# A change to a kernel

A Trainium2 kernel in raw Bass. Each change is traced through the code before it is run; then its result is given, and at the end why.

## The inputs

From the reference program:

~~~python
D_MODEL = 1024
BATCH = 1
SEQ = 256
DEPTH = 2
N_META = 16
CHUNK = 128
PAD = CHUNK
ROPE_THETA = 10000.0
EPS = 1e-6
LB_FLOOR = 1e-30
RET_HEADS = 4
RET_DK = 128
RET_DV = 256
HG_HEADS = 8
HG_DK = 128
HG_DV = 128
DA_HEADS = 8
DA_DH = 64
DA_DV = 2 * DA_DH
N_BRANCH = 3
BRANCH_WIDTH = 1024
D_FF = 2816
CONV_W = 3
Q_BLOCK = 128
MASK_VALUE = -1e30
RET_QK_W = RET_HEADS * RET_DK
RET_V_W = RET_HEADS * RET_DV
HG_K_W = HG_HEADS * HG_DK
HG_V_W = HG_HEADS * HG_DV
DA_QK_W = DA_HEADS * 2 * DA_DH
DA_V_W = DA_HEADS * DA_DV
IN_SPLITS = (RET_QK_W, RET_QK_W, RET_V_W, RET_V_W, HG_K_W, HG_K_W, HG_V_W, HG_V_W, DA_QK_W, DA_QK_W, DA_V_W, N_BRANCH * D_MODEL)
IN_WIDTH = sum(IN_SPLITS)
F32 = jnp.float32
N_EVEN = (DEPTH + 1) // 2
N_ODD = DEPTH // 2
MEM_LEN = 256
NORM_EPS = 1e-6
MLA_HEADS = 8
MLA_NOPE = 64
MLA_ROPE = 32
MLA_QK = MLA_NOPE + MLA_ROPE
MLA_V = 64
MLA_Q_RANK = 384
MLA_KV_RANK = 256
ROPE_BASE = 10000.0
RW_HEADS = 8
RW_HEAD = 64
RW_DIM = RW_HEADS * RW_HEAD
def setup_inputs(seed=0):
    out = dict(first_inputs(seed))
    for name, value in second_inputs(seed + 1).items():
        if name != "x":
            out[name + "_2"] = value
    return out
def setup_inputs(seed=0):
    import zlib
    import numpy as np
    out = dict(_drawn_inputs(seed))
    spreads = {}
    factors = {'da_subln_g': 2.749,
     'ffn_conv_b': 3.36,
     'mla_q_norm_2': 6.647,
     'mla_kv_norm_2': 3.754,
     'mla_q_hnorm_2': 7.172,
     'mla_k_hnorm_2': 7.194,
     'rw_a0_2': 2.961,
     'rw_ln_b_2': 6.118,
     'ssm_conv_b_2': 3.108,
     'xa_norm_x_2': 7.274,
     'xa_norm_mem_2': 5.133,
     'xa_q_hnorm_2': 8.0,
     'xa_k_hnorm_2': 6.944}
    for name, (base, spread) in spreads.items():
        noise = np.random.default_rng([zlib.crc32(name.encode()), seed]).standard_normal(out[name].shape)
        drawn = base * np.exp(spread * noise) if base else spread * noise
        out[name] = __import__('jax').numpy.asarray(drawn.astype(out[name].dtype))
    for name, factor in factors.items():
        out[name] = (out[name] * factor).astype(out[name].dtype)
    return out
~~~

## The kernel

This version passes the check below. Parts that the changes do not touch are left out, as marked.

~~~python
import math
from contextlib import ExitStack
import numpy as np
import concourse.bass as bass
from concourse import mybir
F32 = mybir.dt.float32
F32R = mybir.dt.float32r
I32 = mybir.dt.int32
U8 = mybir.dt.uint8
ALU = mybir.AluOpType
ACT = mybir.ActivationFunctionType
X = mybir.AxisListType.X
P = 128
NT = 272
NM = 16
PW = 25300
NS = 256
MLT, ADD, SUB, MAX, MIN = ALU.mult, ALU.add, ALU.subtract, ALU.max, ALU.min
TOK = [(0, 16), (16, 128), (144, 128)]
def vec_plan():
    names = []
    for li in range(2):
        names += [(f"nm{li}", 8), (f"nf{li}", 8), (f"cw{li}", 132), (f"cb{li}", 44), (f"sg{li}", 1)]
    names += [("hlb0", 8), ("hlb1", 8), ("nfin", 8), ("evn", 8), ("qn", 3), ("kvn", 2), ("qh", 1), ("kh", 1),
              ("mu", 14), ("w0", 4), ("a0", 4), ("kk", 4), ("ka", 4), ("rk", 4), ("lng", 4), ("lnb", 4),
              ("odn", 8), ("scw", 96), ("scb", 24), ("sdt", 1), ("sal", 1), ("sd", 16), ("sgn", 16)]
    for i in range(2):
        names += [(f"xn{i}", 8), (f"xm{i}", 8), (f"xq{i}", 1), (f"xk{i}", 1), (f"fn{i}", 8)]
    at, plan = 0, {}
    for n, w in names:
        plan[n] = (at, w)
        at += w
    return plan, at
CONSTS = [("ident", 128), ("ones", 128), ("bones", 128), ("p1", 128), ("p2", 128), ("p3", 128), ("neg", 128),
          ("c1", NT), ("s1", NT), ("c2", NT), ("s2", NT), ("dm", 4 * NT), ("inv3", 1)]
MASKS = 17
def const_plan():
    at, plan = 0, {}
    for n, w in CONSTS:
        plan[n] = (at, w)
        at += w
    return plan, at
class Queue:
    def __init__(self, name, sem, chain):
        self.name, self.sem, self.chain, self.n, self.items = name, sem, chain, 0, []
    def __call__(self, fn, *waits, inc=True):
        w = [x for x in flat(waits)]
        if self.chain and self.n:
            w.append((self.sem, self.n))
        self.items.append((w, fn, self.sem if inc else None, 1))
        if inc:
            self.n += 1
        return (self.sem, self.n)
    @property
    def t(self):
        return (self.sem, self.n)
    def dma(self, out, in_, sem, *waits):
        self.items.append((list(flat(waits)), lambda e: e.dma_start(out, in_), sem, 16))
    def emit(self, eng):
        seen = {}
        for waits, fn, sem, by in self.items:
            for s, v in waits:
                if v > seen.get(id(s), 0):
                    eng.wait_ge(s, v)
                    seen[id(s)] = v
            ins = fn(eng)
            if sem is not None:
                ins.then_inc(sem, by)
def flat(x):
    for y in x:
        if y is None:
            continue
        if isinstance(y, list):
            yield from flat(y)
        else:
            yield y
def bc(ap, n):
    return ap.unsqueeze(len(ap.shape)).broadcast_to(list(ap.shape) + [n])
def build(nc, A, out_ap):
    plan = []
    with ExitStack() as ctx:
        _build(nc, A, out_ap, ctx, "l_", None, plan)
    with ExitStack() as ctx:
        _build(nc, A, out_ap, ctx, "", plan, [])
def _build(nc, A, out_ap, ctx, tag, blocks, seen_blocks):
    def sb(name, shape, dt=F32):
        return ctx.enter_context(nc.sbuf_tensor(tag + name, shape, dt))
    def sem(name):
        return ctx.enter_context(nc.semaphore(tag + name))
    PE = Queue("tensor", sem("s_pe"), False)
    V = Queue("vector", sem("s_v"), True)
    S = Queue("scalar", sem("s_a"), True)
    G = Queue("gpsimd", sem("s_g"), True)
    SY = Queue("sync", sem("s_sy"), False)
    NRAW, NHL = 2, 4
    raw = [sb(f"raw{i}", [P, 2048]) for i in range(NRAW)]
    rsem = [sem(f"s_raw{i}") for i in range(NRAW)]
    WH = [sb(f"wh{i}", [P, 1024], F32R) for i in range(NHL)]
    WL = [sb(f"wl{i}", [P, 1024], F32R) for i in range(NHL)]
    XH, XL = sb("xh", [P, 8, NT], F32R), sb("xl", [P, 8, NT], F32R)
    h = sb("h", [P, 8, NT])
    plan, nv = vec_plan()
    vec = sb("vec", [P, nv])
    cplan, ncst = const_plan()
    cst = sb("cst", [P, ncst])
    msk = sb("msk", [P, MASKS, P], U8)
    sm = sb("sm", [P, 64])
    TB = sb("tb", [P, 2, NT])
    lam_in = TB[:, :, :].rearrange("p a b -> p (a b)")[:, 0:512]
    rs = sb("rs", [P, 2, NT])
    BX = SQ = sb("bx", [P, 4, NT])
    RSb = sb("rsb", [P, 2 * 656])
    PB = sb("pbuf", [P, 2, 2 * NT])
    lbt = sb("lbt", [P, 6, 8])
    with nc.sbuf_tensor(tag + "pool", [P, PW], F32) as POOL:
        pass
    with nc.sbuf_tensor(tag + "hidh", [P, 22, NT], F32R) as HIDH, nc.sbuf_tensor(tag + "hidl", [P, 22, NT], F32R) as HIDL:
        pass
    with nc.sbuf_tensor(tag + "below", [P, 8192], F32), nc.sbuf_tensor(tag + "x2h", [P, 8, NS], F32R) as X2H, \
            nc.sbuf_tensor(tag + "x2l", [P, 8, NS], F32R) as X2L:
        pass
    def pv(at, shape, parts=P):
        n = int(np.prod(shape))
        assert at + n <= PW, (at, shape)
        v = POOL[0:parts, at:at + n]
        if len(shape) == 2:
            v = v.rearrange("p (a b) -> p a b", b=shape[1])
        if len(shape) == 3:
            v = v.rearrange("p (a b c) -> p a b c", b=shape[1], c=shape[2])
        return v
    banks = [ctx.enter_context(nc.psum_tensor(f"{tag}pb{i}", [P, 512], F32)) for i in range(8)]
    bfree = [None] * 8
    pnext = [0]
    def C(n, a=0, b=None):
        at, w = cplan[n]
        return cst[:, at + a:at + (w if b is None else b)]
    def vc(n, j=0, rows=(0, P)):
        at, w = plan[n]
        return vec[rows[0]:rows[1], at + j:at + j + 1]
    ident = C("ident")
    s_in = sem("s_in")
    nin = [0]
    def load(dst, src):
        S.dma(dst, src, s_in)
        nin[0] += 16
    load(h[:, :, :], A["h0"].rearrange("p (k t) -> p k t", t=NT))
    load(vec[:, :], A["vecs"])
    load(cst[:, :], A["consts"])
    load(POOL[:, 2200:2200 + MASKS * P], A["masks"])
    load(lam_in, A["lam"].broadcast_to([P, 512]))
    IN = (s_in, nin[0])
    EPS6, EPSL = sm[:, 60:61], sm[:, 61:62]
    V(lambda e: e.memset(sm[:, :], 0.0))
    V(lambda e: e.memset(EPS6, 1e-6))
    V(lambda e: e.memset(EPSL, 64e-5))
    ONE = sm[:, 62:63]
    V(lambda e: e.memset(ONE, 1.0))
    V(lambda e: e.tensor_copy(msk[:, :, :], POOL[:, 2200:2200 + MASKS * P].rearrange("p (a b) -> p a b", b=P)), IN)
    rsfree = [None, None]
    bxfree = sqfree = [None] * 4
    tbfree = [None, None]
    def mm(out, l, r, a, z, *w, inc=None):
        return PE(lambda e: e.matmul(out, lhsT=l, rhs=r, start=a, stop=z, skip_group_check=True),
                  *w, inc=z if inc is None else inc)
    def tr(out, i, idn, *w, inc=True):
        return PE(lambda e: e.transpose(out, i, idn), *w, inc=inc)
    spent = [0.0]
    def width(o):
        n_ = 1
        for x in o.shape[1:]:
            n_ *= x
        return n_
    def cost(Q, o, times=1):
        spent[0] += (0.25 + width(o) / 1200) if Q is S else (0.13 + times * width(o) / 960)
    table = [None]
    def tables(f):
        if f in (ACT.Exp, ACT.Ln):
            if table[0] != "ln_exp":
                S.items.append(([], lambda e: e.preload_act_table_set("natural_log_exp_and_others"), None, 0))
                table[0] = "ln_exp"
        elif f in (ACT.Sigmoid, ACT.Sin):
            table[0] = "other"
    def tt(Q, o, a, b, op, *w):
        cost(Q, o)
        return Q(lambda e: e.tensor_tensor(o, a, b, op), *w)
    def ts(Q, o, a, s1, op0, s2=None, op1=None, *w):
        cost(Q, o)
        if op1 is None:
            return Q(lambda e: e.tensor_scalar(o, a, s1, None, op0), *w)
        return Q(lambda e: e.tensor_scalar(o, a, s1, s2, op0, op1), *w)
    def stt(o, a, s, b, op0, op1, *w):
        cost(V, o)
        return V(lambda e: e.scalar_tensor_tensor(out=o, in0=a, scalar=s, in1=b, op0=op0, op1=op1), *w)
    def act(o, i, f, *w, scale=1.0, bias=0.0, acc=None):
        tables(f)
        cost(S, o)
        if acc is None:
            return S(lambda e: e.activation(o, i, f, bias=bias, scale=scale), *w)
        return S(lambda e: e.activation(o, i, f, bias=bias, scale=scale, accum_out=acc), *w)
    def cp(Q, o, i, *w):
        cost(Q, o)
        if Q is S:
            return S(lambda e: e.activation(o, i, ACT.Copy), *w)
        return Q(lambda e: e.tensor_copy(o, i), *w)
    def rcp(o, i, *w):
        cost(V, o, 6)
        return V(lambda e: e.reciprocal(o, i), *w)
    def sigm(o, i, *w, scale=1.0):
        if scale < 0:
            t = ts(V, o, i, 44.0, MIN, None, None, *w)
        else:
            t = ts(V, o, i, -44.0, MAX, None, None, *w)
        act(o, o, ACT.Exp, t, scale=-scale)
        act(o, o, ACT.Ln, bias=ONE[0:o.shape[0]])
        return act(o, o, ACT.Exp, scale=-1.0)
    def rsqrt_mean(dst, src, n, eps, *w):
        act(dst, src, ACT.Ln, *w, scale=1.0 / n, bias=eps)
        return act(dst, dst, ACT.Exp, scale=-0.5)
    class Norm:
        def __init__(self, src, n, kt=8):
            self.src, self.n, self.kt, self.done, self.pending = src, n, kt, 0, []
        def push(self, k, w):
            sq = SQ[:, k % 4, 0:self.n]
            t = act(sq, self.src[:, k, :], ACT.Square, w, sqfree[k % 4])
            self.pending.append((k, sq, t))
        def sum(self, keep=0):
            while len(self.pending) > keep:
                k, sq, t = self.pending.pop(0)
                m = mm(banks[7][:, 0:self.n], C("ones"), sq, self.done == 0, self.done == self.kt - 1,
                       t, bfree[7] if self.done == 0 else None, inc=True)
                sqfree[k % 4] = m
                self.done += 1
                self.last = m
        def finish(self, dst, gname, w=None):
# ... lines 235 to 240 left out
            for k in range(self.kt):
                x = BX[:, k % 4, 0:n_]
                q = stt(x, self.src[:, k, :], vc(gname, k), rs[:, 0, 0:n_], MLT, MLT, t, bxfree[k % 4])
                rsfree[0] = q
                out.append(split_x(k, x, n_, q, w))
# ... lines 246 to 248 left out
    def split_x(k, x, n_, *w, to=None):
        flush_x()
        hi, lo = to or (XH, XL)
        tok = []
        a = act(hi[:, k, 0:n_], x, ACT.Copy, *w)
        late.append((tok, lo[:, k, 0:n_], x, hi[:, k, 0:n_].bitcast(F32), a))
        return tok
    late = []
    def flush_x():
        while late:
            tok, lo, x, hi, a = late.pop(0)
            tok.append(tt(V, lo, x, hi, SUB, a))
    def split_all(src, n_, *w):
        kt, out = src.shape[1], []
        hk = kt // 2
        acts = []
        for k in range(0, kt, hk):
            acts.append(act(XH[:, k:k + hk, 0:n_], src[:, k:k + hk, :], ACT.Copy, *w))
        for i, k in enumerate(range(0, kt, hk)):
            out += [tt(V, XL[:, k:k + hk, 0:n_], src[:, k:k + hk, :], XH[:, k:k + hk, 0:n_].bitcast(F32), SUB, acts[i])] * hk
        return out
    def norm_now(src, n_, dst, gname, w):
        nm = Norm(src, n_)
        for k in range(8):
            nm.push(k, w)
            nm.sum(1)
        return nm.finish(dst, gname, w)
# ... lines 276 to 282 left out
    def send(bi):
        src, kn, cn = blocks[bi]
        i = bi % NRAW
        w_ = parted[last_piece[bi - NRAW]] if bi >= NRAW else (IN if bi == 0 else None)
        SY.dma(raw[i][:, 0:kn * cn].rearrange("p (k c) -> p k c", c=cn), src, rsem[i], w_)
    def part(upto):
        while len(parted) <= min(upto, len(pieces) - 1):
            g = len(parted)
            bi, o, kn = pieces[g]
            while sent[0] <= bi + NRAW - 1 and sent[0] < len(blocks) and (
                    sent[0] < NRAW or last_piece[sent[0] - NRAW] < g):
                send(sent[0])
# ... lines 295 to 303 left out
    def take(Wv, k0, kn, c0, cn):
        seen_blocks.append((Wv[:, k0:k0 + kn, c0:c0 + cn], kn, cn))
        if blocks is not None:
            assert blocks[taken[0]][1:] == (kn, cn)
        taken[0] += 1
    def piece():
        g = taken[1]
        taken[1] += 1
        if blocks is not None:
            part(g + NHL - 1)
        return g, parted[g] if blocks is not None else None
    credit = [0.0]
    SLOT = 0.58
    def step(bg, budget=None):
        if bg is None:
            return False
        credit[0] = 1.0 if budget is None else min(credit[0], 0.8) + budget
        if credit[0] > 0:
            at_ = spent[0]
            try:
                next(bg)
            except StopIteration:
                return False
            credit[0] -= spent[0] - at_ + 0.05
        return True
    def project(W, KT, c0, cn, places, rhs, n, w, evac, bg=None, budget=None):
        Wv = W.rearrange("(k p) c -> p k c", p=P)
        chunks = [(k0, min(8, KT - k0)) for k0 in range(0, KT, 8)]
        bank = []
        for _ in places:
            bank.append(pnext[0] % 3)
            pnext[0] += 1
        for k0, kn in chunks:
            take(Wv, k0, kn, c0, cn)
        for k0, kn in chunks:
            for mi, place in enumerate(places):
                g, there = piece()
                b = bank[mi]
                o = banks[b][:, 0:n]
                hi, lo = WH[g % NHL], WL[g % NHL]
                for k in range(kn):
                    kk = k0 + k
                    xh, xl = rhs(kk)
                    wk = w[kk] if isinstance(w, list) and len(w) == KT else w
                    c = slice(k * P, (k + 1) * P)
                    mm(o, hi[:, c], xh, kk == 0, False, there, wk, bfree[b] if kk == 0 else None)
                    mm(o, hi[:, c], xl, False, False)
                    last = mm(o, lo[:, c], xh, False, kk == KT - 1, inc=k == kn - 1)
                    if k % 2 and k < kn - 1:
                        step(bg, SLOT)
                hlfree[g % NHL] = last
                if k0 + kn == KT:
                    bfree[b] = evac(place, o, last)
                step(bg, SLOT)
    def drain(bg):
        while step(bg):
            pass
    def copier(dst, w=None):
        turn = [0]
        def f(place, o, t):
            turn[0] += 1
            return cp(S if turn[0] % 2 else V, dst(place), o, t, w)
        return f
    def both():
        return [V.t, S.t]
    def linear(W, KT, c0, cn, rhs, n, w, evac, bg=None, base=0):
        for a in range(0, cn, 256):
            c = min(256, cn - a)
            project(W, KT, c0 + a, c, [base + (a + o) // P for o in range(0, c, P)], rhs, n, w, evac, bg)
    def token_major(dst, toks, n, w=None):
        pend = []
        def flush():
            while pend:
# ... lines 377 to 386 left out
                Q = S if j % 2 else V
                for i, tn, o in outs:
                    bfree[b] = cp(Q, dst[0:tn, i, j * P:(j + 1) * P], banks[b][0:tn, o:o + P], m, w)
        def f(place, o, t):
            flush()
            x = TB[:, place % 2, 0:n]
            r = cp(V if place % 2 else S, x, o, t, tbfree[place % 2])
            pend.append((place, x, r))
            return r
        f.flush = flush
        return f
    def linear_t(W, KT, c0, cn, rhs, n, w, dst, toks, bg=None, free=None):
        f = token_major(dst, toks, n, free)
        linear(W, KT, c0, cn, rhs, n, w, f, bg)
        f.flush()
    def attention(heads, maps, kd, qf, kf, vf, qtiles, ktiles, causal, ev, bufs, w, obase, lam=None, W3=None, bk=(3, 4, 5, 6, 7)):
# ... lines 403 to 409 left out
        for u in range(len(units) + 1):
            if u < len(units):
# ... lines 412 to 415 left out
                for m in range(maps):
                    B = banks[b0[m]]
# ... lines 418 to 443 left out
            if pend:
# ... lines 445 to 447 left out
                B = banks[bk[2]]
# ... lines 449 to 464 left out
                if qi == len(qtiles) - 1:
                    O = banks[bk[3 + hh % 2]]
# ... lines 467 to 481 left out
    def logsig(dst, src, tmp, *w):
        a = act(tmp, src, ACT.Abs, *w)
        act(tmp, tmp, ACT.Exp, scale=-1.0)
        a = act(tmp, tmp, ACT.Ln, bias=ONE)
        return stt(dst, src, 0.0, tmp, MIN, SUB, a, *w)
# ... lines 487 to 506 left out
    PBV = [PB[:, i, :].rearrange("p (m k) -> p m k", m=2) for i in range(2)]
    class Off:
        def __init__(self, base, q0):
            self.base, self.q0 = base, q0
        def __getitem__(self, key):
            r, c = key
            return self.base[r, c.start - self.q0:c.stop - self.q0]
    def wts(q0s, sizes):
        out = []
        for i in range(2):
            o, row = 656 * i, []
            for q0, n in zip(q0s, sizes):
                row.append(Off(RSb[:, o:o + n], q0))
                o += n
            out.append(row)
        return out
    def rope(dst, src, perm, cc, ss, scale, w, bank, j, n=NT, rows=P):
        B = banks[bank]
        tmp = BX[0:rows, j, 0:n]
        t = mm(B[0:rows, 0:n], C(perm)[0:rows, 0:rows], src, True, True, w, bfree[bank])
        t = stt(tmp, B[0:rows, 0:n], scale, ss, MLT, MLT, t, bxfree[j])
        bfree[bank] = t
        stt(dst, src, scale, cc, MLT, MLT, w)
        bxfree[j] = tt(V, dst, dst, tmp, ADD)
        return bxfree[j]
    def rms_out(src, k, n, feat, bank, w, q, onesm=None, rows=P, eps=EPS6):
        om = C("ones") if onesm is None else onesm
        for j in range(k):
# ... lines 535 to 543 left out
        return t
    def rms_gen(src, k, n, feat, bank, w, q, rows=P):
        for j in range(k):
            t = act(BX[0:rows, 2 + j, 0:n], src(j), ACT.Square, w, bxfree[2 + j])
        yield
        for j in range(k):
            m = mm(banks[bank][0:rows, 0:n], C("ones")[0:rows, 0:rows], BX[0:rows, 2 + j, 0:n], j == 0, j == k - 1, t,
                   bfree[bank])
        for j in range(k):
            bxfree[2 + j] = m
        yield
        t = rsqrt_mean(rs[0:rows, q, 0:n], banks[bank][0:rows, 0:n], feat, EPS6[0:rows], m, rsfree[q])
        bfree[bank] = t
        return t
    HQ, HK, HC = pv(0, [8, NT]), pv(2176, [8, NT]), pv(4352, [8, NT])
    WK = [pv(6528, [4, NT]), pv(7616, [4, NT])]
# ... lines 560 to 562 left out
    HV = pv(9216, [3, 1024])
    DV = pv(12288, [3, 1024])
    DQ, DK = pv(15360, [8, NT]), pv(17536, [8, NT])
    RQ, RK = pv(19712, [4, NT]), pv(20800, [4, NT])
    BH = pv(21888, [8, NT])
    MG = pv(0, [24, NT])
    HGR = pv(6528, [8, NT])
    RV = HV
    DO = DQ
    YB = pv(6528, [8, NT])
    RO = pv(12288, [8, NT])
    RG = DK
    LA = float(np.log(np.float32(1e-30)))
    def halves(x, t0, s, i):
        return x[:, :, t0:NT].rearrange("p h (b two s) -> p h b two s", two=2, s=s)[:, :, :, i, :]
# ... lines 578 to 611 left out
    def hgrn(li, w):
# ... lines 613 to 615 left out
        for half in range(2):
# ... lines 617 to 621 left out
            for lv in range(10):
                Wk = WK[lv % 2]
                if lv < 8:
# ... lines 625 to 632 left out
                    L = R = Wk
                    yield
                elif lv == 8:
# ... lines 636 to 641 left out
                    L = R = Wk
                else:
                    L, R = k_, q_
                    t = kdone
                if lv <= 6 or lv == 9:
                    mi = lv if lv <= 6 else 7
                    for (ti, (t0_, tn), at) in ((1, TOK[1], AT1), (2, TOK[2], AT2), (0, TOK[0], AT0)):
                        if ti == 0 and lv in (4, 5, 6):
                            continue
                        B = 3 + ti
# ... lines 652 to 663 left out
                else:
                    for hd in range(4):
                        B = 6 + hd // 2
# ... lines 667 to 674 left out
            for hd in range(4):
                hh = 4 * half + hd
                b = 6 + hd % 2
                O = banks[b]
# ... lines 679 to 687 left out
    def retention(w):
        for hh in range(4):
# ... lines 690 to 693 left out
            for ti, (t0, tn) in enumerate(TOK):
                B = banks[4 + ti]
# ... lines 696 to 705 left out
            for e2 in range(2):
                bi = (7, 3)[e2]
                O = banks[bi]
# ... lines 709 to 725 left out
        def ev(hh, o, t):
            a = yield from rms_gen(lambda j: o, 1, NT, 128, 5, t, 1)
            g = sm[:, 8 * li + 3:8 * li + 4]
            rsfree[1] = stt(DO[:, hh, :], o, g, rs[:, 1, :], MLT, MLT, a)
            return rsfree[1]
# ... lines 731 to 735 left out
    def glu(w1, half, n, w, conv=None):
        GT, FT = pv(12000, [2, NT]), pv(12544, [6, NT])
        ff, ffree = [0], [None] * 6
        rest = []
        def second():
            flush_x()
            while rest:
                rest.pop(0)()
        def taps(o, t, ch, dsts, free):
            cw, cb = conv
            t = act(dsts, o, ACT.Identity, t, free, scale=vc(cw, 3 * ch + 2), bias=vc(cb, ch))
            stt(dsts[:, 1:n], o[:, 0:n - 1], vc(cw, 3 * ch + 1), dsts[:, 1:n], MLT, ADD, t)
            return stt(dsts[:, 2:n], o[:, 0:n - 2], vc(cw, 3 * ch), dsts[:, 2:n], MLT, ADD)
        def tmp():
            ff[0] += 1
            i = ff[0] % 6
            return i, FT[:, i, 0:n]
        def gate(place, o, t):
            g = GT[:, place % 2, 0:n]
            if not conv:
                i, s_ = tmp()
                a = act(s_, o, ACT.Sigmoid, t, ffree[i])
                q = ffree[i] = tt(V, g, o, s_, MLT, a)
                second()
                return q
# ... lines 761 to 763 left out
            def fin():
                i, s_ = tmp()
                a = act(s_, src, ACT.Sigmoid, f, ffree[i])
                ffree[i] = ffree[k] = tt(V, g, src, s_, MLT, a)
            rest.append(fin)
            return f
# ... lines 770 to 779 left out
            def part_x():
                ffree[k] = split_x(place, x, n, q, to=(HIDH, HIDL))
# ... lines 782 to 791 left out
    def rhs_n(n):
        return lambda k: (XH[:, k, 0:n], XL[:, k, 0:n])
    def add_to_h(n, nm):
        def f(place, o, t):
            nm.sum(1)
            r = tt(V, h[:, place, 0:n], h[:, place, 0:n], o, ADD, t)
            nm.push(place, r)
            return r
        return f
# ... lines 801 to 807 left out
    def to(buf, w=None):
        return copier(lambda j: buf[:, j, :], w)
    d = norm_now(h, NT, None, "nm0", [IN])
    for li in range(2):
        W = A["w_in"][li]
        start = [V.t, PE.t, S.t] if li else None
        linear(W, 8, at["hf"], 1024, rhs, NT, d, to(HK, start))
        gp = hgrn_prep(li, both())
        linear(W, 8, at["hq"], 1024, rhs, NT, d, to(HQ), bg=gp)
        linear_t(W, 8, at["hi"], 1024, rhs, NT, d, HV, TOK, bg=gp)
        drain(gp)
        g1 = hgrn(li, both())
        linear(W, 8, at["dq"], 1024, rhs, NT, d, to(DQ), bg=g1)
        linear(W, 8, at["dk"], 1024, rhs, NT, d, to(DK), bg=g1)
        linear_t(W, 8, at["dv"], 1024, rhs, NT, d, DV, TOK, bg=g1)
        linear(W, 8, at["rq"], 512, rhs, NT, d, to(RQ), bg=g1)
        linear(W, 8, at["rk"], 512, rhs, NT, d, to(RK), bg=g1)
        drain(g1)
        hgd = [V.t, S.t, PE.t]
        g2 = diff_attn(li, hgd)
        linear(W, 8, at["hg"], 1024, rhs, NT, d, to(HGR, hgd), bg=g2)
        linear_t(W, 8, at["rv"], 1024, rhs, NT, d, RV, TOK, bg=g2, free=hgd)
        linear(W, 8, at["mg"], 3072, rhs, NT, d, to(MG, hgd), bg=g2)
        drain(g2)
        w2 = [V.t, S.t, PE.t]
        act(RO, HGR, ACT.Sigmoid, w2)
# ... lines 834 to 837 left out
        g5 = retention([w2, g4])
        linear(W, 8, at["rg"], 1024, rhs, NT, d, to(RG, w2), bg=g5)
        def branch(n_, src, first, bg, w):
            ws = split_all(src, NT, w, PE.t)
            def ev_y(place, o, t):
                y = YB[:, place, :]
                if first:
                    return tt(V, y, o, MG[:, 8 * n_ + place, :], MLT, t, g3, w2)
                x = BX[:, 1, :]
                r = tt(V, x, o, MG[:, 8 * n_ + place, :], MLT, t, bxfree[1])
                bxfree[1] = tt(V, y, y, x, ADD)
                return r
            linear(A["w_branch"][li, n_], 8, 0, 1024, rhs, NT, ws, ev_y, bg=bg)
        branch(2, DO, True, g5, w2)
        branch(1, BH, False, g5, g4)
        drain(g5)
        for q in range(2):
            qs = slice(4 * q, 4 * q + 4)
# ... lines 856 to 860 left out
        nm = Norm(h, NT)
        linear(A["w_out"][li], 8, 0, 1024, rhs, NT, ws, add_to_h(NT, nm))
        d = nm.finish(None, f"nf{li}", PE.t)
        t = glu(A["w_ffn_in"][li], 2816, NT, d, conv=(f"cw{li}", f"cb{li}"))
        nm = Norm(h if li == 0 else h[:, :, NM:NT], NT if li == 0 else NS)
        linear(A["w_ffn_out"][li], 22, 0, 1024, lambda k: (HIDH[:, k, :], HIDL[:, k, :]), NT, t, add_to_h(NT, nm))
        if li == 0:
            d = nm.finish(None, "nm1", PE.t)
# ... lines 869 to 873 left out
    for k in range(8):
        stt(H2[:, k, :], h[:, k, NM:NT], vc("nfin", k), rs[:, 0, 0:n], MLT, MLT, t, PE.t)
    cp(V, h[:, :, 0:n], H2)
    MEM = pv(PW - 2048, [8, NS])
# ... lines 878 to 884 left out
    UQ, UKV, LW = pv(13312, [3, 768]), pv(15616, [2, 1024]), pv(21504, [1024])
# ... lines 886 to 890 left out
    SW = (s_w, 80)
# ... lines 892 to 899 left out
    for c in (c1, c2, c3):
        stt(C3[:, :], T3[:, :], -c, C3[:, :], MLT, ADD)
    ts(V, C3[:, :], C3[:, :], 3.1415925, MIN, -3.1415925, MAX)
    act(S3[:, :], C3[:, :], ACT.Sin, V.t)
# ... lines 904 to 912 left out
    for k in range(8):
        tt(V, MEM[:, k, :], MEM[:, k, :], rs[:, 0, 0:n], MLT, t)
    rh = rhs_n(n)
    def headnorm(src, dst, rows, feat, gain, w, q, bank, onesm=None, extra=1.0):
        a = rms_out(lambda j: src, 1, n, feat, bank, w, q, rows=rows, onesm=onesm)
        g = gain
        stt(dst, src, g, rs[0:rows, q, 0:n], MLT, MLT, a, w)
        rsfree[q] = V.t
        if extra != 1.0:
            ts(V, dst, dst, extra, MLT)
        return V.t
    K0, V0 = pv(0, [4, NS]), pv(1024, [2, 512])
    KS = PB[:, :, :].rearrange("p a b -> p (a b)")[:, 0:1024].rearrange("p (a b) -> p a b", b=NS)
    VS = RSb[:, 0:1024].rearrange("p (a b) -> p a b", b=512)
    CK, CV = pv(2048, [4, NS]), pv(3072, [2, 512])
    K1_, V1_ = pv(PW - 2048, [4, NS]), pv(PW - 1024, [2, 512])
    def chain(*gens):
        for g_ in gens:
            yield from g_
    def memory_kv(i, K_, V_, bg):
        wm = []
        free = PE.t
        for k in range(8):
            x = TB[:, k % 2, 0:n]
            t = ts(V, x, MEM[:, k, :], vc(f"xm{i}", k), MLT, None, None, tbfree[k % 2])
            wm.append(split_x(k, x, n, t, free))
            tbfree[k % 2] = wm[-1]
        flush_x()
        linear(A["xa_wkv"][i], 8, 0, 512, rh, n, wm, copier(lambda j: K_[:, j, :], both()), bg=bg)
        linear_t(A["xa_wkv"][i], 8, 512, 512, rh, n, wm, V_, TK2, bg=bg)
    def key_norm(i, K_):
        w = both()
        for j in range(4):
            a = yield from rms_gen(lambda jj: K_[:, j, :], 1, n, 128, 4, w, 0)
            rsfree[0] = stt(K_[:, j, :], K_[:, j, :], vc(f"xk{i}"), rs[:, 0, 0:n], MLT, MLT, a)
            yield
    def move_kv():
        t = [both(), PE.t]
        G(lambda e: e.tensor_copy(KS, K0), t)
        G(lambda e: e.tensor_copy(VS, V0), t)
        yield
    def cross(i, nm):
        K_, V_ = ((CK, CV), (K1_, V1_))[i]
        Q_, O_ = pv(4096, [4, NS]), pv(5120, [4, NS])
        d = nm.finish(None, f"xn{i}", PE.t)
        def evq(place, o, t):
            return headnorm(o, Q_[:, place, :], P, 128, vc(f"xq{i}"), t, place % 2, 3, extra=128 ** -0.5)
        linear(A["xa_wq"][i], 8, 0, 512, rh, n, d, evq)
        def ev(hh, o, t):
            yield
            return cp(S, O_[:, hh, :], o, t)
        g = attention(4, 1, 128, lambda hh, m: Q_[:, hh, :], lambda hh, m: K_[:, hh, :],
                      lambda hh, ki: V_[:, ki, hh * P:(hh + 1) * P], [(128, 128, 256), (0, 128, 256)], TK2, False, ev,
                      {"P": PBV, "wT": wts([0, 0], [256, 256])}, [V.t, S.t, PE.t, G.t], lambda hh: 0)
        drain(g)
        nm = Norm(h[:, :, 0:n], n)
        ws = split_all(O_, n, both(), PE.t)
        linear(A["xa_wo"][i], 4, 0, 1024, rh, n, ws, add_to_h(n, nm))
        return nm
    def ffn(i, nm):
        d = nm.finish(None, f"fn{i}", PE.t)
        t = glu(A["ffn_w13"][i], 2816, n, d)
        nm = Norm(h[:, :, 0:n], n)
        if i == 1:
            nm.push = lambda k, w: None
            nm.sum = lambda keep=0: None
        linear(A["ffn_w2"][i], 22, 0, 1024, lambda k: (HIDH[:, k, 0:n], HIDL[:, k, 0:n]), n, t, add_to_h(n, nm))
        return nm
    w = [V.t, PE.t, S.t]
    d = norm_now(h[:, :, 0:n], n, None, "evn", w)
    CL = pv(0, [5, NS])
    CN = pv(1280, [5, NS])
    QH, KH, VH = pv(2560, [8, NS]), pv(4608, [8, NS]), pv(6656, [2, 512])
    MO = pv(7680, [8, NS])
    RR = pv(9728, [14, NS])
    WI = A["ev_w_in"]
    def ev_c(place, o, t):
        if place == 5:
            for hh in range(8):
                r = cp(V, KH[64:96, hh, :], o[64:96, :], t)
            return r
        return cp(S, CL[:, place, :], o, t)
    linear(WI, 8, 0, 640, rh, n, d, ev_c)
    project(WI, 8, 576, 128, [5], rh, n, d, ev_c)
    for (a0_, k_, gn, feat) in ((0, 3, "qn", 384), (3, 2, "kvn", 256)):
        for k in range(k_):
# ... lines 999 to 1003 left out
        for k in range(k_):
            stt(CN[:, a0_ + k, :], CL[:, a0_ + k, :], vc(gn, k), rs[:, 0, 0:n], MLT, MLT, t)
    cnd = V.t
    def ev_rw(place, o, t):
        return cp(S if place % 2 else V, RR[:, place, :], o, t)
    linear(WI, 8, 672, 512, rh, n, d, ev_rw)
    for hh in range(8):
        b = pnext[0] % 3
# ... lines 1012 to 1023 left out
        for k in range(2):
            m = mm(banks[b][:, :], CN[:, 3 + k, ti * P:(ti + 1) * P],
                   UKV[:, k, :].rearrange("p (h c) -> p h c", c=P)[:, :, 64:128], k == 0, k == 1, cnd, bfree[b])
        bfree[b] = cp(S, VH[:, ti, :], banks[b][:, :], m)
    def mla_prep():
        w = both()
        for hh in range(8):
            for dst, gn, sc in ((QH, "qh", 96 ** -0.5), (KH, "kh", 1.0)):
                x = dst[0:96, hh, :]
                a = yield from rms_gen(lambda j: x, 1, n, 96, 4, w, 0, rows=96)
                rsfree[0] = t = stt(x, x, vc(gn, 0, (0, 96)), rs[0:96, 0, 0:n], MLT, MLT, a, w)
                yield
                rope(x, x, "p3", C3[:, :], S3[:, :], sc, t, 3, 0, n=n, rows=96)
                yield
    def ev_m(hh, o, t):
        yield
        r0 = 64 * (hh % 2)
        return cp(S, MO[r0:r0 + 64, hh // 2, :], o, t)
    def mla():
        yield from mla_prep()
        yield from attention(8, 1, 96, lambda hh, m: QH[0:96, hh, :], lambda hh, m: KH[0:96, hh, :],
                             lambda hh, ki: VH[:, ki, 64 * hh:64 * hh + 64], [(128, 128, 256), (0, 128, 128)], TK2, True,
                             ev_m, {"P": PBV, "wT": wts([0, 128], [256, 128])}, [V.t, S.t, PE.t],
                             lambda hh: 64 * (hh % 2))
    bgc = chain(mla(), key_norm(0, K0), move_kv())
    linear(WI, 8, 672 + 512, 1280, rh, n, d, ev_rw, bg=bgc, base=4)
    rwd = both()
    memory_kv(0, K0, V0, bgc)
    drain(bgc)
    rwd = [rwd, G.t]
    def rwkv():
        rwd = both()
        for j in range(14):
            x = RR[:, j, :]
            tmp = BX[:, j % 4, 0:n]
            tt(V, tmp[:, 1:n], x[:, 0:n - 1], x[:, 1:n], SUB, rwd)
            ts(V, tmp[:, 0:1], x[:, 0:1], -1.0, MLT)
            stt(x, tmp, vc("mu", j), x, MLT, ADD)
            if j % 4 == 3:
                yield
        R_, K1, V1 = RR[:, 0:4, :], RR[:, 4:8, :], RR[:, 8:12, :]
        XW, XG = RR[:, 12, :], RR[:, 13, :]
        CW, AA, GG, KK = pv(13312, [4, NS]), pv(14336, [4, NS]), pv(15360, [4, NS]), pv(16384, [4, NS])
        act(XW[0:64, :], XW[0:64, :], ACT.Exp, V.t, scale=2.0)
        ts(V, XW[0:64, :], XW[0:64, :], 1.0, ADD, None, None, S.t)
        rcp(XW[0:64, :], XW[0:64, :])
        ts(V, XW[0:64, :], XW[0:64, :], -2.0, MLT, 1.0, ADD)
        yield
        sigm(XG, XG, V.t)
        w = both()
        yield
        for kind, rows, x, dst in ((0, slice(0, 64), XW[0:64, :], CW), (1, slice(64, 128), XW[64:128, :], AA),
# ... lines 1076 to 1089 left out
            if kind < 2:
                sigm(dst, dst, V.t)
            yield
        TMP = pv(0, [4, NS])
        ta = TMP[:, :, :]
        ts(V, TMP, CW, -math.exp(-0.5), MLT, None, None, S.t)
        for j in range(4):
            spent[0] += 0.6
            V(lambda e, j=j: e.tensor_tensor_scan(CW[:, j, :], ONE.broadcast_to([P, n]), TMP[:, j, :], 0.0, MLT, ADD))
        E20 = sm[:, 59:60]
        V(lambda e: e.memset(E20, 10.0 * math.log(2.0)))
        yield
        for j in range(4):
            ts(V, KK[:, j, :], K1[:, j, :], vc("kk", j), MLT)
        sq = BX[:, :, 0:n]
        t = act(sq, KK, ACT.Square, V.t)
        yield
        for q in range(2):
            for i in range(2):
                m = mm(banks[3 + q][:, i * n:(i + 1) * n], C("bones"), sq[:, 2 * q + i, :], True, True, t, bfree[3 + q])
        yield
        for q in range(2):
            bfree[3 + q] = t = ts(V, TMP[:, 2 * q:2 * q + 2, :], banks[3 + q][:, :].rearrange("p (a t) -> p a t", a=2), 1e-24,
                                  MAX, None, None, m)
        act(TMP, TMP, ACT.Ln, t, scale=float(2 ** 20))
        yield
        t = act(TMP, TMP, ACT.Exp, scale=-0.5, bias=E20)
        tt(V, KK, KK, TMP, MLT, t)
        for j in range(4):
            ts(V, TMP[:, j, :], AA[:, j, :], -1.0, ADD, vc("ka", j), MLT)
        stt(K1, TMP, 1.0, K1, ADD, MLT)
        tt(V, AA, AA, KK, MLT)
        yield
        AR = pv(17408, [4, 512]).rearrange("p j (c x t) -> p j c x t", c=2, x=2)
        BT, KT_ = pv(19456, [4, NS]), pv(20480, [4, NS])
        VT = pv(21504, [2, 512])
        TK_ = pv(14336, [2, 512])
        UU = pv(7168, [1, 512])
        WW = pv(12800, [512])
        SS = lam_in[:, 0:256].rearrange("p (j v) -> p j v", j=4)
        EP, EM, EA = pv(1024, [4, NS]), pv(2048, [4, NS]), pv(3072, [4, NS])
        for c in range(2):
            cs = slice(c * P, (c + 1) * P)
            mid = CW[:, :, c * P + 63:c * P + 64].broadcast_to([P, 4, P])
            tt(V, EP[:, :, cs], CW[:, :, cs], mid, SUB)
            tt(V, EM[:, :, cs], mid, CW[:, :, cs], SUB)
            tt(V, EA[:, :, c * P + 1:(c + 1) * P], CW[:, :, c * P:(c + 1) * P - 1],
               CW[:, :, c * P + 63:c * P + 64].broadcast_to([P, 4, P - 1]), SUB)
            if c == 0:
                ts(V, EA[:, :, 0:1], CW[:, :, 63:64], -1.0, MLT)
            else:
                tt(V, EA[:, :, P:P + 1], CW[:, :, P - 1:P], CW[:, :, P + 63:P + 64], SUB)
        t = V.t
        for x in (EP, EM, EA):
            t = act(x, x, ACT.Exp, t)
            yield
        for c in range(2):
            cs = slice(c * P, (c + 1) * P)
            stt(AR[:, :, c, 0, :], KK[:, :, cs], -1.0, EA[:, :, cs], MLT, MLT, t)
            tt(V, AR[:, :, c, 1, :], R_[:, :, cs], EP[:, :, cs], MLT)
        tt(V, BT, AA, EM, MLT)
        tt(V, KT_, K1, EM, MLT)
        dec = sm[:, 48:52]
        tt(V, dec.unsqueeze(2), CW[:, :, P + 63:P + 64], CW[:, :, 63:64], SUB)
        act(dec, dec, ACT.Exp, V.t)
        w = both()
        yield
# ... lines 1157 to 1165 left out
        LR = pv(0, [8, 512])
        XX, XT, YY = pv(4096, [8, P]), pv(5120, [8, P]), pv(6144, [8, P])
        t = V(lambda e: e.memset(LR, 0.0), both())
        YO = pv(16384, [4, NS])
        pl = [m]
        for c in range(2):
# ... lines 1172 to 1205 left out
            for lv in range(1, 7):
                ys = []
                for q in range(2):
                    hs = slice(4 * q, 4 * q + 4)
                    B = 3 + q
# ... lines 1211 to 1216 left out
                for q in range(2):
                    hs = slice(4 * q, 4 * q + 4)
                    if lv < 6:
                        B = 5
# ... lines 1221 to 1269 left out
                    for hp in range(2):
                        hh = 2 * j + hp
                        r = slice(64 * hp, 64 * hp + 64)
                        vs = slice(64 * hh, 64 * hh + 64)
                        mm(banks[7][r, 64 * j:64 * j + 64], TK_[:, 0, vs], UU[:, 0, vs], True, False, t, bfree[7])
                        m = mm(banks[7][r, 64 * j:64 * j + 64], TK_[:, 1, vs], VT[:, 0, vs], False, True)
                for j in range(4):
                    bfree[7] = ts(V, SS[:, j, :], banks[7][:, 64 * j:64 * j + 64], dec[:, j:j + 1], MLT, None, None, m)
                pl[0] = m
                yield
        for j in range(4):
            y = YO[:, j, :]
            T0_, T1_ = BX[:, 0, 0:n], BX[:, 1, 0:n]
            m = mm(banks[3][:, 0:n], C("bones"), y, True, True, S.t, V.t, bfree[3])
            bfree[3] = stt(y, banks[3][:, 0:n], -1.0 / 64, y, MLT, ADD, m)
            a = rms_out(lambda jj: y, 1, n, 64, 4, V.t, 0, onesm=C("bones"), eps=EPSL)
            stt(y, y, vc("lng", j), rs[:, 0, 0:n], MLT, MLT, a)
            stt(T0_, R_[:, j, :], vc("rk", j), K1[:, j, :], MLT, MLT, m)
            rsfree[0] = V.t
            m = mm(banks[3][:, 0:n], C("bones"), T0_, True, True, V.t)
            bfree[3] = tt(V, T1_, banks[3][:, 0:n], V1[:, j, :], MLT, m)
            stt(y, y, vc("lnb", j), T1_, ADD, ADD)
            tt(V, MO[:, 4 + j, :], y, GG[:, j, :], MLT)
            yield
    gr = rwkv()
    step(gr)
    memory_kv(1, K1_, V1_, gr)
    drain(gr)
    kvt = [G(lambda e: e.tensor_copy(CK, KS), both(), PE.t), G(lambda e: e.tensor_copy(CV, VS))]
    nm = Norm(h[:, :, 0:n], n)
    ws = split_all(MO, n, both(), PE.t)
    linear(A["ev_w_out"], 8, 0, 1024, rh, n, ws, add_to_h(n, nm))
    nm = ffn(0, cross(0, nm))
    d = nm.finish(None, "odn", PE.t)
    Z, XC, BC = pv(0, [16, NS]), pv(4096, [16, NS]), pv(8192, [8, NS])
    CB = pv(10240, [4, 384])
    XTK = pv(11776, [2, 2048])
    DT, CUM = pv(15872, [NS], 32), pv(16128, [NS], 32)
    DTT, CUT = pv(16384, [2, 32]), pv(16448, [2, 32])
    MR = [pv(16512 + 384 * i, [384]) for i in range(4)]
    ER = [pv(18048 + 384 * i, [384]) for i in range(4)]
    WO = A["od_w_in"]
    def ev_dt(place, o, t):
        cp(V, CUM, o[96:128, :], t)
        t = ts(V, CUM, CUM, vc("sdt", 0, (0, 32)), ADD)
        r = t
        act(DT, CUM, ACT.Abs, t)
        act(DT, DT, ACT.Exp, scale=-1.0)
        a = act(DT, DT, ACT.Ln, bias=ONE[0:32])
        stt(DT, CUM, 0.0, DT, MAX, ADD, a)
        act(sm[0:32, 52:53], vc("sal", 0, (0, 32)), ACT.Exp, V.t)
        ts(V, sm[0:32, 53:54], sm[0:32, 52:53], -1.0, MLT, None, None, S.t)
        ts(V, CUM, DT, sm[0:32, 53:54], MLT)
        V(lambda e: e.tensor_tensor_scan(CUM, ONE[0:32].broadcast_to([32, n]), CUM, 0.0, MLT, ADD))
        return r
    project(WO, 8, 5024, 128, [0], rh, n, d, ev_dt)
    dtd = V.t
    for i in range(2):
        tr(banks[3][:, 64 * i:64 * i + 32], DT[:, i * P:(i + 1) * P], C("ident")[0:32, 0:32], dtd, bfree[3])
        m = tr(banks[3][:, 64 * i + 32:64 * i + 64], CUM[:, i * P:(i + 1) * P], C("ident")[0:32, 0:32])
    for i in range(2):
        cp(V, DTT[:, i, :], banks[3][:, 64 * i:64 * i + 32], m)
        bfree[3] = cp(V, CUT[:, i, :], banks[3][:, 64 * i + 32:64 * i + 64])
    cfree = [None] * 4
    def ev_x(place, o, t):
        j = place % 2
        dst = XC[:, place, :] if place < 16 else BC[:, place - 16, :]
        c = BX[:, j, 0:n]
        s_ = TB[:, j, 0:n]
        w4 = lambda q: vc("scw", 4 * place + q)
        ts(V, c, o, w4(3), MLT, vc("scb", place), ADD, t)
        for q in (1, 2, 3):
            r = stt(c[:, q:n], o[:, 0:n - q], w4(3 - q), c[:, q:n], MLT, ADD)
        finish_x()
        def fin():
            a = sigm(s_, c)
            tt(V, dst, c, s_, MLT, a)
            if place < 16:
                xdone[0] = place + 1
        xrest.append(fin)
        return r
    xrest, xdone = [], [0]
    def finish_x():
        while xrest:
            xrest.pop(0)()
    gk = key_norm(1, K1_)
    linear(WO, 8, 2048 + 2048, 1024, rh, n, d, ev_x, bg=gk, base=16)
    drain(gk)
    finish_x()
    bcd = both()
    for g in range(4):
        for st in range(2):
            nl = n - st * P
            b = 4 + st
            m = mm(banks[b][:, 0:nl], BC[:, g, st * P:(st + 1) * P], BC[:, 4 + g, st * P:n], True, True, bcd, bfree[b])
            o0 = 0 if st == 0 else 256
            bfree[b] = cp(V, CB[:, g, o0:o0 + nl], banks[b][:, 0:nl], m)
            G(lambda e, g=g, o0=o0: e.affine_select(out=CB[:, g, o0:o0 + P], in_=CB[:, g, o0:o0 + P],
                                                    compare_op=ALU.is_ge, fill=0.0, base=0, pattern=[[1, P]],
                                                    channel_multiplier=-1), V.t)
    cbd = G.t
    def ssd(w):
        while xdone[0] < 1:
            yield
        mfree = [None] * 4
        efree = [None] * 4
        ready = []
        xtd = [None] * 16
        def turn(j, w):
            for ti in range(2):
                m = tr(banks[7][:, ti * P:(ti + 1) * P], XC[:, j, ti * P:(ti + 1) * P], ident, w, V.t, bfree[7])
            yield
            bfree[7] = xtd[j] = cp(S if j % 2 else V, XTK[:, :, j * P:(j + 1) * P],
                                   banks[7][:, 0:n].rearrange("p (a b) -> p a b", a=2), m)
        def decays(hh, w):
            g, b = hh // 8, 3 + hh % 2
            E_, M_ = ER[hh % 4], MR[hh % 4]
# ... lines 1387 to 1389 left out
            bfree[b] = act(E_[:, n:384], banks[b][:, P:n], ACT.Relu, scale=-1.0, bias=CUT[:, 1, hh:hh + 1])
            a = act(E_, E_, ACT.Exp, scale=-1.0)
            yield
            stt(M_[:, 0:n], E_[:, 0:n], DTT[:, 0, hh:hh + 1], CB[:, g, 0:n], MLT, MLT, a, mfree[hh % 4])
            t = stt(M_[:, n:384], E_[:, n:384], DTT[:, 1, hh:hh + 1], CB[:, g, n:384], MLT, MLT)
            efree[hh % 4] = t
            ready.append((hh, t))
            yield
        def values(hh, t):
            M_ = MR[hh % 4]
            bo = 5 + (hh // 2) % 2
            r = slice(64 * (hh % 2), 64 * (hh % 2) + 64)
            cs = slice(64 * hh, 64 * hh + 64)
            mm(banks[bo][r, 0:n], XTK[:, 0, cs], M_[:, 0:n], True, False, t, w, xtd[hh // 2],
               bfree[bo])
            m = mm(banks[bo][r, P:n], XTK[:, 1, cs], M_[:, n:384], False, True)
            mfree[hh % 4] = m
            if hh % 2:
                j = hh // 2
                bfree[bo] = stt(XC[:, j, :], XC[:, j, :], vc("sd", j), banks[bo][:, 0:n], MLT, ADD, m)
        live, nexth = [], 0
        while live or nexth < 32:
            if nexth < 32 and len(live) < 2:
                while xdone[0] <= nexth // 2:
                    yield
                if nexth % 2 == 0:
                    yield from turn(nexth // 2, w)
                live.append(decays(nexth, w))
                nexth += 1
# ... lines 1419 to 1421 left out
            yield
            while ready:
                values(*ready.pop(0))
    gs = ssd([cbd, dtd])
    linear(WO, 8, 2048, 2048, rh, n, d, ev_x, bg=gs)
    finish_x()
    linear(WO, 8, 0, 2048, rh, n, d, copier(lambda j: Z[:, j, :]), bg=gs)
    drain(gs)
    t = both()
    zt = []
# ... lines 1432 to 1440 left out
    for g in range(4):
# ... lines 1442 to 1447 left out
        for j in range(4):
            k = 4 * g + j
            x = XC[:, k, :]
            t = stt(x, x, vc("sgn", k), rs[:, g % 2, 0:n], MLT, MLT, a)
            ws.append(split_x(k % 8, x, n, t, PE.t, to=(XH, XL) if k < 8 else (X2H, X2L)))
    flush_x()
    nm = Norm(h[:, :, 0:n], n)
    linear(A["od_w_out"], 16, 0, 1024, lambda k: (XH[:, k, 0:n], XL[:, k, 0:n]) if k < 8 else
           (X2H[:, k - 8, :], X2L[:, k - 8, :]), n, ws, add_to_h(n, nm))
    ffn(1, cross(1, nm))
    s_o = sem("s_o")
    SY.dma(out_ap.rearrange("p (k t) -> p k t", t=NS), h[:, :, 0:n], s_o, V.t)
    SY.items.append(([(s_o, 16)], lambda e: e.nop(), None, 0))
    if blocks is None:
        return
    block = ctx.enter_context(nc.Block())
    @block.sync
    def _(eng):
        SY.emit(eng)
    @block.tensor
    def _(eng):
        PE.emit(eng)
    @block.vector
    def _(eng):
        V.emit(eng)
    @block.scalar
    def _(eng):
        S.emit(eng)
    @block.gpsimd
    def _(eng):
        G.emit(eng)
def constants():
    plan, total = const_plan()
    c = np.zeros((P, total), np.float32)
    def put(name, a):
        a = np.asarray(a, np.float32)
        at, w = plan[name]
        c[0:a.shape[0], at:at + a.shape[1]] = a
    i = np.arange(P)
# ... lines 1487 to 1489 left out
    def perm(size, first, half):
        m = np.zeros((P, P))
        for b in range(first, P if first == 0 else first + size, size):
            for j in range(half):
                m[b + half + j, b + j] = -1
                m[b + j, b + half + j] = 1
        return m
# ... lines 1497 to 1508 left out
    for hh in range(4):
        lg = np.log1p(-2.0 ** (-5.0 - hh))
        dm.append(np.where(gap >= 0, np.exp(lg * np.maximum(gap, 0)), 0.0) * 128 ** -0.5)
    put("dm", np.concatenate(dm, 1))
    inv3 = np.zeros((96, 1), np.float32)
# ... lines 1514 to 1528 left out
def kernel(**inputs):
    import concourse.bacc as _bacc
    from concourse import mybir as _mybir
    from concourse.bass_utils import run_bass_kernel_spmd as _run
    I = {k: np.asarray(v) for k, v in inputs.items()}
    vplan, nv = vec_plan()
    vec = np.zeros((P, nv), np.float32)
    def put(name, a):
        a = np.asarray(a)
        at, w = vplan[name]
        a = a.reshape(-1, P) if a.size % P == 0 else a.reshape(1, -1)
        vec[0:a.shape[1], at:at + a.shape[0]] = a.T
    for li in range(2):
        put(f"nm{li}", I["norm_mix_g"][li])
# ... lines 1543 to 1562 left out
    def fold(a):
        return a.T.reshape(8, P, -1).transpose(1, 0, 2).reshape(P, -1)
# ... lines 1565 to 1576 left out
    for name, a in arrays.items():
        a = np.ascontiguousarray(a)
        sent[f"in_{name}"] = a
        A[name] = nc.dram_tensor(f"in_{name}", a.shape, _mybir.dt.from_np(a.dtype), kind="ExternalInput").ap()
    out = nc.dram_tensor("outT", (P, 8 * NS), _mybir.dt.float32, kind="ExternalOutput").ap()
# ... lines 1582 to 1586 left out
~~~

## The check

Each version is built for the chip and then run in the instruction-level simulator with its race detector on. The run must end, and the outputs must be finite and agree with the reference within bounds. A version can fail by a data race, a semaphore race, a deadlock, NaN or inf, wrong values, a read of memory that it has not written, or a refusal by the build. The simulator fills memory that was never written with NaN and refuses most reads of bytes that still belong to an earlier tile.

## Change 1, to the kernel above

~~~diff
--- before.py
+++ after.py
@@ -174,7 +174,13 @@
         spent[0] += (0.25 + width(o) / 1200) if Q is S else (0.13 + times * width(o) / 960)
     table = [None]
     def tables(f):
-        if f in (ACT.Exp, ACT.Ln):
+        if f == ACT.Exp and table[0] == "exp":
+            return
+        if f == ACT.Tanh:
+            if table[0] != "exp":
+                S.items.append(([], lambda e: e.preload_act_table_set("exp_and_others"), None, 0))
+                table[0] = "exp"
+        elif f in (ACT.Exp, ACT.Ln):
             if table[0] != "ln_exp":
                 S.items.append(([], lambda e: e.preload_act_table_set("natural_log_exp_and_others"), None, 0))
                 table[0] = "ln_exp"
@@ -940,10 +946,10 @@
         flush_x()
         linear(A["xa_wkv"][i], 8, 0, 512, rh, n, wm, copier(lambda j: K_[:, j, :], both()), bg=bg)
         linear_t(A["xa_wkv"][i], 8, 512, 512, rh, n, wm, V_, TK2, bg=bg)
-    def key_norm(i, K_):
+    def key_norm(i, K_, bank):
         w = both()
         for j in range(4):
-            a = yield from rms_gen(lambda jj: K_[:, j, :], 1, n, 128, 4, w, 0)
+            a = yield from rms_gen(lambda jj: K_[:, j, :], 1, n, 128, bank, w, 0)
             rsfree[0] = stt(K_[:, j, :], K_[:, j, :], vc(f"xk{i}"), rs[:, 0, 0:n], MLT, MLT, a)
             yield
     def move_kv():
@@ -1045,7 +1051,7 @@
                              lambda hh, ki: VH[:, ki, 64 * hh:64 * hh + 64], [(128, 128, 256), (0, 128, 128)], TK2, True,
                              ev_m, {"P": PBV, "wT": wts([0, 128], [256, 128])}, [V.t, S.t, PE.t],
                              lambda hh: 64 * (hh % 2))
-    bgc = chain(mla(), key_norm(0, K0), move_kv())
+    bgc = chain(mla(), key_norm(0, K0, 4), move_kv())
     linear(WI, 8, 672 + 512, 1280, rh, n, d, ev_rw, bg=bgc, base=4)
     rwd = both()
     memory_kv(0, K0, V0, bgc)
@@ -1294,6 +1300,9 @@
     gr = rwkv()
     step(gr)
     memory_kv(1, K1_, V1_, gr)
+    gk = key_norm(1, K1_, 0)
+    while step(gk):
+        step(gr)
     drain(gr)
     kvt = [G(lambda e: e.tensor_copy(CK, KS), both(), PE.t), G(lambda e: e.tensor_copy(CV, VS))]
     nm = Norm(h[:, :, 0:n], n)
@@ -1330,7 +1339,8 @@
     for i in range(2):
         cp(V, DTT[:, i, :], banks[3][:, 64 * i:64 * i + 32], m)
         bfree[3] = cp(V, CUT[:, i, :], banks[3][:, 64 * i + 32:64 * i + 64])
-    cfree = [None] * 4
+    c0_ = plan["scw"][0]
+    ts(V, vec[:, c0_:c0_ + 120], vec[:, c0_:c0_ + 120], 0.5, MLT)
     def ev_x(place, o, t):
         j = place % 2
         dst = XC[:, place, :] if place < 16 else BC[:, place - 16, :]
@@ -1342,8 +1352,8 @@
             r = stt(c[:, q:n], o[:, 0:n - q], w4(3 - q), c[:, q:n], MLT, ADD)
         finish_x()
         def fin():
-            a = sigm(s_, c)
-            tt(V, dst, c, s_, MLT, a)
+            a = act(s_, c, ACT.Tanh, r)
+            stt(dst, s_, 1.0, c, ADD, MLT, a)
             if place < 16:
                 xdone[0] = place + 1
         xrest.append(fin)
@@ -1352,9 +1362,7 @@
     def finish_x():
         while xrest:
             xrest.pop(0)()
-    gk = key_norm(1, K1_)
-    linear(WO, 8, 2048 + 2048, 1024, rh, n, d, ev_x, bg=gk, base=16)
-    drain(gk)
+    linear(WO, 8, 2048 + 2048, 1024, rh, n, d, ev_x, base=16)
     finish_x()
     bcd = both()
     for g in range(4):
~~~

### Trace

1. The hunks in order.
   - `tables`: adds a branch for `ACT.Tanh` ("exp_and_others"), and an early return for `Exp` while that set is active.
   - `key_norm` gains `bank`, passed to `rms_gen`.
   - `chain(... key_norm(0, K0, 4) ...)`: bank 4, as before.
   - After `memory_kv(1, K1_, V1_, gr)`: `gk = key_norm(1, K1_, 0)`, then `while step(gk): step(gr)`. This touches K1_, BX, rs[:, 0] and bank 0, interleaved with `rwkv`.
   - `cfree` is removed; 120 columns of `vec` from "scw" are halved on V.
   - `fin` in `ev_x`: `sigm` becomes a Tanh ACTIVATE into TB plus one `stt`.
   - `linear(WO, ..., base=16)` loses `bg=gk` and its `drain(gk)`.

2. Tables. `table[0]` is updated as instructions are recorded on S, and S is emitted in that same order. A Tanh in any state but "exp" records a load first. An Exp in state "exp" needs none: the Trainium skill puts exp and tanh together in `exp_and_others`. An Ln in state "exp" falls to the second branch and loads "natural_log_exp_and_others". Sigmoid sets "other", so a later Exp or Tanh reloads. The skill puts Relu, Copy and Abs in every set. The selection holds.

3. Half-scaled weights. In `vec_plan`, ("scw", 96) is followed by ("scb", 24), so 96 + 24 = 120 columns are exactly these two. `c` then holds x/2, and `stt(dst, s_, 1.0, c, ADD, MLT, a)` gives (tanh(x/2) + 1)·x/2 = x·sigmoid(x). The `ts` runs on V and the conv operations run later on V, whose queue chains each entry on the previous count. Values and order agree.

4. `fin` and its buffers. Can place 18 overwrite TB[:, 0] or BX[:, 0] while place 16's `fin` uses them? `fin` of 16 is recorded inside `ev_x(17)`, and its `stt` waits for Tanh `a`. `ev_x(18)` writes `c` on V after that `stt`. Its own Tanh waits `r` of place 18, a later V count than the `stt` that read TB[:, 0]. `r` is local to each call, so the closure keeps its own. Both reuses are ordered.

5. Bank 0 in `key_norm(1, K1_, 0)`. `project` uses banks 0 to 2, but `memory_kv` has returned before `gk` starts, and the printed `rwkv` lines use banks 3, 4, 5 and 7. The matmul waits `bfree[0]`, and `rms_gen` sets it afterwards. `w = both()` covers the copies into K1_. On the printed lines the bank is free.

6. BX is the next shared buffer. `rms_gen` with j = 0 records `act(BX[0:rows, 2 + j, 0:n], src(j), ACT.Square, w, bxfree[2 + j])`, so it writes BX[:, 2, 0:256]. It yields, and only in the next segment records a matmul reading BX[:, 2, 0:256] on PE, waiting the Square's count and `bfree[bank]`. It then sets `bxfree[2] = m`. Call the three segments of each head A (Square), B (matmul) and C (Ln, Exp, `stt`); four heads give 12 yields.
   `rwkv` has `sq = BX[:, :, 0:n]` and `t = act(sq, KK, ACT.Square, V.t)`, which writes all four BX rows, row 2 included. It names neither `bxfree` nor any PE count. It yields, and the next segment reads `sq[:, 2 * q + i, :]` on PE; q = 1, i = 0 is row 2. The question is whether this lands inside the interleaved loop.

7. How far `gr` has come. The first `step(gr)` runs j = 0..3: each j costs about 0.396 + 0.131 + 0.397 = 0.92, so 3.69, and credit falls to 1 − 3.69 − 0.05 = −2.74. Each place in `project` steps at k = 1, 3, 5 and at its end: 4 steps. `memory_kv` has 4 + 4 places, so 32 steps at 0.58.
   - j = 4..7 (3.74) runs at step 5.
   - j = 8..11 (3.74) runs at step 12.
   - j = 12, 13 with the XW work, `rcp` costing 1.73 (4.88 in all), runs at step 18.
   - `sigm(XG, ...)` (1.84) runs at step 27.
   - The first segment of the `kind` loop runs at step 30, leaving two more steps, 1.16 of credit at most beyond its remainder.

   So `gr` is at the `kind` loop when `memory_kv` ends. Lines 1076 to 1089 of that loop are left out, so additional yields there cannot be counted. With only the printed yields, kind 1, kind 2 and the scan segment stand before the `sq` segment.

8. Trips of the new loop under the printed yields.
   - gk A (head 0), gr kind 1.
   - gk B (head 0), gr kind 2.
   - gk C (head 0), gr scan segment ending at the E20 memset.
   - gk A (head 1): S writes BX row 2; gr records KK and the `sq` ACTIVATE: S writes rows 0 to 3.
   - gk B (head 1): PE reads BX row 2.

   PE waits for A's S count only, so it may start as soon as A is done. The `sq` ACTIVATE waits for `V.t` and the previous S count. V's newest work is the `ts` into KK, which waits on nothing of this matmul. Nothing orders that PE read against the `sq` write of the same 256 columns.

9. Do hidden yields shift this into a safe phase?
   - Segment before `sq` is B: the PE read of row 2 is recorded, then `sq` writes row 2 with no wait on `m`, which is unordered.
   - Segment before `sq` is C: the next gk segment is A of the following head. It writes row 2 on S waiting only `w` and an old `bxfree[2]`, while the `rwkv` matmul on row 2 waits only for the `sq` count. That is unordered too.

   All three phases collide while A, B or C of another head remains. The last safe place needs the `sq` segment after gk's final C, at the twelfth trip or later, which takes about eight more yields in the hidden lines. The former placement, beside `ev_x`, had drained `gr` first, so the two users of BX never mixed.

10. Other accesses. rs[:, 0] is used by `rwkv` only in its final loop, through `rms_out`. K1_ occupies the pool from PW − 2048, and the highest `rwkv` view printed, VT, ends at 22528 < 23252. The removed `drain(gk)` loses nothing, since the new loop exhausts `gk` before `cross(1, nm)`.

11. Weighing. The table, weight and Tanh edits hold. The moved `key_norm` shares BX row 2 with the unguarded `sq` ACTIVATE in `rwkv`, and an S write and a PE read of the same SBUF bytes have no order. Damaged norms would follow as wrong values, but the race detector should report the pair first. The left-out `kind` lines are the remaining doubt. The forecast is a data race.

Verdict before the run: it fails with a data race (chance of passing: 13 in 100).

### Result

The version failed with a data race.

~~~text
RaceCondition: Single-core race (core 0)
WRITE(bx) without proper synchronization with prior op READ(bx) which is PE instruction #11884, but this WRITE is only synchronized with PE instructions through #11883.
Prior Instruction I-13875 :  PE Matmult wait:S[s_a]>=1535 out=[dt.float32@pb0_set:[[512, 128], [1, 256]]] in=[dt.float32@bx_set+544:[[1088, 128], [1, 256]], dt.float32@cst_set+128:[[3073, 128], [1, 128]]] start_tensor_calc=True stop_tensor_calc=True tile_size=(128, 128) tile_position=(0, 0)  update:S[s_pe]++1
Current Instruction I-31658 : ACT Activation wait:S[s_a]>=1535 out=[dt.float32@bx_set:[[1088, 128], [272, 4], [1, 256]]] in=[dt.float32@pool_set+16384:[[25300, 128], [1, 1024]], 0, 1, 0] func=ActivationFunctionType.Square  update:S[s_a]++1
~~~

## Trying a fix

Steps 6, 8 and 9 found this. The ACT Square I-31658 is the `sq` write of all four BX rows. Its S[s_a]>=1535 does not cover matmul I-13875, which reads `key_norm`'s row 2 at bx+544. A wait alone leaves clobbering possible across yields, so `sq` needs its own bytes.

~~~diff
--- before.py
+++ after.py
@@ -1108,5 +1108,5 @@
         for j in range(4):
             ts(V, KK[:, j, :], K1[:, j, :], vc("kk", j), MLT)
-        sq = BX[:, :, 0:n]
+        sq = pv(17408, [4, NS])
         t = act(sq, KK, ACT.Square, V.t)
         yield
~~~

`sq` now lies at 17408 to 18432, inside AR's later range, so the interleaved norm alone uses BX row 2. AR is written on V after the TMP operation that waited for the last `sq` matmul. KK ends at 17408 and K1_ starts at 23252. The risk is a BX or bank 0 use in left-out `rwkv` lines, or a Tanh fault the race hid; a pass is more likely. Chance of passing: 83 in 100.

The patched version passed the check.

The run confirms that moving `sq` out of BX removes the race and lets nothing else in the change fail; the patched version was not run on a chip. It cures the fault. The clobbering across yields that a wait would have left was not tested alone. On the printed lines the norm alone uses row 2 during the interleaving; `tmp = BX[:, j % 4, 0:n]` used it earlier. The patch gives up no overlap and no part of the change.

## Why change 1 failed

The deciding rule, from the Trainium skill, is that engines run in parallel and only semaphores order them. Before the change `drain(gr)` was recorded ahead of `key_norm(1, K1_)`, so the missing `bxfree` wait on the `sq` ACTIVATE met no other user of BX. ScalarE could overwrite row 2 before or while TensorE reads it, so a chip is exposed too (not run).

The trace in hindsight. The forecast was right. Step 6 decided it by finding that the `sq` ACTIVATE names neither `bxfree` nor a PE count; it also named row 2, and step 8 found where the two instructions meet in the new loop under the printed yields. The recounts hold: 3 plus 1 steps for each of 8 places make 32, and four heads of three yields make 12. Steps 7 to 9 lean on the left-out lines of the `kind` loop. The equal s_a count fits step 8's order, A then `sq`; B then `sq`, with no S work between A and B, would fit as well. The failing run settles step 9's doubt: the hidden yields did not carry `sq` past the last head. Step 9 states its bound wrongly in two places: `sq` after A or B collides on the last head too, with no other head remaining, and the twelfth trip is the first safe place, not the last.

To carry over. When a generator is moved to interleave with another, list every scratch buffer both use and check that each write waits for the other's readers and that no yield lets it fall between the other's write and a read recorded later, or give each its own bytes; here one ACTIVATE over all of BX bypassed the `bxfree` tokens.
